# A change to a kernel

A Trainium2 kernel in raw Bass. Each change is traced through the code before it is run; then its result is given, and at the end why.

## The inputs

From the reference program:

~~~python
D_MODEL = 2048
BATCH = 1
SEQ = 256
DEPTH = 1
CHUNK = 64
Q_BLOCK = 128
ROPE_THETA = 10000.0
EPS = 1e-6
DA_HEADS = 8
DA_HEAD_DIM = 128
DA_V_DIM = 2 * DA_HEAD_DIM
DA_QK_WIDTH = DA_HEADS * 2 * DA_HEAD_DIM
DA_WIDTH = DA_HEADS * DA_V_DIM
RW_HEAD_DIM = 64
RW_HEADS = D_MODEL // RW_HEAD_DIM
RW_WIDTH = RW_HEADS * RW_HEAD_DIM
RW_DECAY_RANK = max(32, int(round(math.sqrt(D_MODEL) * 1.8 / 32)) * 32)
RW_AAA_RANK = max(32, int(round(math.sqrt(D_MODEL) * 1.8 / 32)) * 32)
RW_GATE_RANK = max(32, int(round(0.6 * D_MODEL ** 0.8 / 32)) * 32)
RW_GN_EPS = 1e-5 * RW_HEAD_DIM
RW_TOTAL = 3 * RW_WIDTH + RW_DECAY_RANK + RW_AAA_RANK + RW_GATE_RANK
D_FF = -(-8 * D_MODEL // (3 * 256)) * 256
OFF_DA_Q = 0
OFF_DA_K = OFF_DA_Q + DA_QK_WIDTH
OFF_DA_V = OFF_DA_K + DA_QK_WIDTH
OFF_RW = OFF_DA_V + DA_WIDTH
OFF_GATE = OFF_RW + RW_TOTAL
N_IN = OFF_GATE + 2 * D_MODEL
HEAD_DIM = 64
S5_CH = D_MODEL // 4
S5_GROUP = 16
S5_NG = S5_CH // S5_GROUP
S5_P = 64
NSA_KV = 4
def setup_inputs(seed=0):
    out = dict(first_inputs(seed))
    for name, value in second_inputs(seed + 1).items():
        if name != "x":
            out[name + "_2"] = value
    return out
def setup_inputs(seed=0):
    import zlib
    import numpy as np
    out = dict(_drawn_inputs(seed))
    spreads = {}
    factors = {'b_gate': 8.0,
     'rw_w_up': 4.356,
     'rw_k_k': 8.106,
     'rw_ln_b': 8.0,
     's5_lambda_re_2': 64.0,
     's5_lambda_im_2': 64.0,
     's5_log_dt_2': 64.0,
     's5_b_re_2': 64.0,
     's5_b_im_2': 64.0,
     's5_c_re_2': 64.0,
     's5_c_im_2': 64.0,
     's5_b_glu_2': 64.0,
     'nsa_cmp_pos_2': 35.389,
     'rel_bias_2': 6.234,
     'ffn_conv_b_2': 34.545,
     'ln_g_2': 8.275,
     'ln_b_2': 8.452}
    for name, (base, spread) in spreads.items():
        noise = np.random.default_rng([zlib.crc32(name.encode()), seed]).standard_normal(out[name].shape)
        drawn = base * np.exp(spread * noise) if base else spread * noise
        out[name] = __import__('jax').numpy.asarray(drawn.astype(out[name].dtype))
    for name, factor in factors.items():
        out[name] = (out[name] * factor).astype(out[name].dtype)
    return out
~~~

## The kernel

This version passes the check below. Parts that the changes do not touch are left out, as marked.

~~~python
import math
from contextlib import ExitStack
import numpy as np
import concourse.bass as bass
from concourse import mybir
F32 = mybir.dt.float32
ALU = mybir.AluOpType
ACT = mybir.ActivationFunctionType
AX = mybir.AxisListType
P = 128
D = 2048
T = 256
# ... lines 13 to 19 left out
RW_HEADS = 32
RW_TILES = RW_HEADS // 2
C = 64
NCH = T // C
# ... lines 24 to 54 left out
        slot += int(units * slots)
        bank += units
        store += units if name in STORED else 0
    return out, slot, store
# ... lines 59 to 70 stand in the diff
CONST_AT, _at = {}, 0
for _n, _w in CONSTS:
    CONST_AT[_n] = (_at, _at + _w)
    _at += _w
CONST_W = _at
# ... lines 76 to 79 left out
MISC_AT, _at = {}, 0
for _n, _w in MISC:
    MISC_AT[_n] = (_at, _at + _w)
    _at += _w
MISC_W = _at
def constants():
# ... lines 86 to 100 left out
    half = 64
    inv = np.float32(10000.0) ** (-np.arange(half, dtype=np.float32) / np.float32(half))
# ... lines 103 to 105 left out
    put("chunk_keep", (np.arange(T) % C != 0)[None, :].astype(np.float32))
# ... lines 107 to 112 left out
    kk, qq = i[:, None], np.arange(T)[None, :]
    put("past_mask", np.concatenate([kk < qq, (kk < qq)[:, 0:P]], 1))
# ... lines 115 to 118 left out
NSA_AT, _at = {}, 0
for _n, _w in NSA_CONSTS:
    NSA_AT[_n] = (_at, _at + _w)
    _at += _w
NSA_CONST_W = _at
# ... lines 124 to 142 left out
def build(nc, t_in, t_out):
    ctx = ExitStack()
    with ctx:
# ... lines 146 to 150 left out
        def sem(name):
            if name not in sems:
                sems[name] = ctx.enter_context(nc.semaphore(name))
            return sems[name]
# ... lines 155 to 159 left out
        arena = sb("arena", [P, ARENA])
        consts = sb("consts", [P, CONST_W])
        params = sb("params", [P, 16 * len(NORMS) + MISC_W])
        small = sb("small", [P, 64])
        psg = [ctx.enter_context(nc.psum_tensor(f"product_bank{i}", [P, 512], F32)) for i in range(4)]
        pm = [ctx.enter_context(nc.psum_tensor(f"mixer_bank{i}", [P, 512], F32)) for i in range(4)]
# ... lines 166 to 174 left out
        def carve(*widths, at=0):
            out = []
            for w in widths:
                out.append(arena[:, at:at + w])
                at += w
            assert at <= ARENA, at
            return out
        units = scratch("units", [N_STORED, P, 512])
        keep = scratch("rwkv_keep", [RW_TILES, P, KEEP_W])
        l_units = scratch("l_units", [P, C * C])
        m_units = scratch("m_units", [P, C * C])
        bias_rows = scratch("bias_rows", [16, 384])
        kc_dram = scratch("kc_dram", [4, C, 16])
# ... lines 188 to 230 left out
        def wait(eng, s, value):
            if not isinstance(value, int) or value > 0:
                eng.wait_ge(s, value)
        def products(pe, name, src, ready=None, count=1):
# ... lines 235 to 239 left out
            def unit(i, j):
# ... lines 241 to 243 left out
                for n in range(slots):
# ... lines 245 to 251 left out
                    for half in range(2):
                        for k in range(st.blocks):
                            kk = n * st.blocks + k
# ... lines 255 to 265 left out
        def quarters(pe, name, src, ready=None, count=1):
# ... lines 267 to 285 left out
        def unit_done(eng, st, i, j):
            slots, per_slot = int(max(1, st.slots)), max(1, int(1 / st.slots))
            eng.wait_ge(w_used, i * 4 * slots + st.slot + (j // per_slot + 1) * slots)
        def store_units(act, name):
            st = PLAN[name]
            def unit(i, j):
# ... lines 292 to 294 left out
                act.activation(ostage[:, o, :], psg[b][:, :], ACT.Copy).then_inc(bank_free[b], 1)
                act.wait_ge(bank_free[b], i + (st.bank + j) // 4 + 1)
                row = i * 4 + (st.store + j)
                act.dma_start(units[bass.ds(row, 1), :, :].rearrange("o p n -> p (o n)") if not isinstance(row, int)
                              else units[row, :, :], ostage[:, o, :]).then_inc(stored[o], 16)
            groups(act, st)(unit)
        def store_quarters(act, name):
            st = PLAN[name]
            for u in range(st.units):
# ... lines 304 to 309 left out
                act.activation(ostage[:, o, :], psg[b][:, :], ACT.Copy).then_inc(bank_free[b], 1)
# ... lines 311 to 313 left out
        def stage_stored(eng, name):
            st = PLAN[name]
            end = st.store + st.units
            for o in range(RING):
                wait(eng, stored[o], 16 * ((end - o + RING - 1) // RING))
        def load_inputs(pool):
# ... lines 320 to 322 left out
            pool.memset(small[:, 0:1], EPS)
            pool.memset(small[:, 1:2], DA_EPS)
            pool.memset(small[:, 2:3], GN_EPS)
            pool.memset(small[:, 3:4], LN_EPS)
            pool.memset(small[:, 4:5], math.pi / 2).then_inc(sem("small_set"), 1)
        eps_col = {EPS: 0, DA_EPS: 1, GN_EPS: 2}
        def norm_space():
            sq, r = carve(DB * T, T, at=11264)
            return sq.rearrange("p (b t) -> p b t", b=DB), r
        def bc_b(v):
            return v.unsqueeze(1).to_broadcast([P, DB, T])
        def bc_t(v):
            return v.unsqueeze(2).to_broadcast([P, DB, T])
        TURN = {n: k + 1 for k, n in enumerate(["mix_pre", "mix_post", "ffn_pre", "ffn_post", "norm1", "norm2", "norm3"])}
        def rms_act(act, tag, src, ready=None):
# ... lines 338 to 340 left out
            act.activation(sq, src, ACT.Square).then_inc(sem("norm_squares"), 1)
            act.wait_ge(sem("norm_sum"), TURN[tag])
            act.activation(r, pm[0][:, 0:T], ACT.Sqrt, bias=small[:, 0:1]).then_inc(sem("norm_root"), 1)
# ... lines 344 to 349 left out
        def rms_dve(dve, tag, src, gain, dst, add_to=None, done=None):
# ... lines 351 to 354 left out
            dve.tensor_tensor(dst, src, bc_b(r), ALU.mult)
            dve.drain()
            last = dve.tensor_tensor(dst, dst, bc_t(norm_param(gain)), ALU.mult)
            if add_to is not None:
                dve.drain()
                last = dve.tensor_tensor(add_to, add_to, dst, ALU.add)
            last.then_inc(sem(done), 1)
        def ln_act(act, n):
# ... lines 363 to 366 left out
            act.activation(r, pm[1][:, 0:T], ACT.Sqrt, bias=small[:, 3:4]).then_inc(sem("norm_root"), 1)
# ... lines 368 to 395 left out
        def into_y(act, name):
            st = PLAN[name]
            def unit(i, j):
                b = (st.bank + j) % 4
                unit_done(act, st, i, j)
                act.activation(yT[:, 2 * j:2 * j + 2, :], psg[b][:, :].rearrange("p (h t) -> p h t", h=2),
                               ACT.Copy).then_inc(bank_free[b], 1)
            for u in range(st.units):
# ... lines 404 to 419 stand in the diff
        def rw1_pool(pool):
            pool.memset(rwx[:, :, :, 0:1], 0.0).then_inc(sem("rw_prev_zero"), 1)
            stage_stored(pool, "lora")
            lo = PLAN["lora"].store
            pool.dma_start(arena[:, 4096:4096 + 512], units[lo, :, :]).then_inc(sem("lora_loaded"), 16)
            pool.dma_start(rw["gl"], units[lo + 1, :, :]).then_inc(sem("lora_loaded"), 16)
            for b in range(RW_TILES):
                s = b % 2
                if b >= 2:
                    pool.wait_ge(sem("rw1_tile_done"), b - 1)
                got = sem(f"rw1_in{s}")
                pool.dma_start(rwp[:, s, :], t_in["rw_pack"][b, :, :]).then_inc(got, 16)
                for c in range(3):
                    j = 16 * c + b
                    pool.dma_start(rwx[:, s, c, 1:257], rwkv_unit(j // 2)[:, (j % 2) * T:(j % 2) * T + T])\
                        .then_inc(got, 16)
# ... lines 436 to 442 stand in the diff
            dve.wait_ge(sem("params_loaded"), 16)
            for n, (buf, mu) in enumerate([(rw["wl"], "mu_wl"), (rw["al"], "mu_al"),
                                           (rw["gl"][:, 0:256], "mu_gl0"), (rw["gl"][:, 256:512], "mu_gl1")]):
# ... lines 446 to 448 left out
                dve.tensor_scalar(rw["d"][:, 0:1], buf[:, 0:1], -1.0, None, ALU.mult)
                dve.drain()
                last = dve.scalar_tensor_tensor(buf, rw["d"], misc(mu), buf, ALU.mult, ALU.add)
# ... lines 452 to 472 stand in the diff
                dve.tensor_scalar(rw["kp"], rw["a"], -1.0, pcol(s, "k_a"), ALU.add, ALU.mult)
                dve.drain()
                dve.tensor_tensor_scan(rw["cum"], const("chunk_keep"), rw["sg"], 0.0, ALU.mult, ALU.add)
                dve.scalar_tensor_tensor(rw["kp"], rw["kp"], 1.0, xk, ALU.add, ALU.mult)
                dve.drain()
                dve.tensor_tensor(rw["cumex"], rw["cum"], rw["sg"], ALU.subtract)
                dve.scalar_tensor_tensor(rw["rk"], xr, pcol(s, "r_k"), rw["kp"], ALU.mult, ALU.mult)\
                    .then_inc(sem("rw1_cum"), 1)
                dve.wait_ge(sem("rw1_norm"), b1)
                dve.tensor_scalar(rw["nrm"], rw["nrm"], 1e-12, None, ALU.max)
                dve.drain()
                dve.reciprocal(rw["nrm"], rw["nrm"])
                dve.drain()
                dve.tensor_tensor(rw["kk"], rw["kk"], rw["nrm"], ALU.mult)
# ... lines 487 to 514 stand in the diff
            act.activation(rw["gl"], rw["gl"], ACT.Sigmoid).then_inc(sem("lora_ready"), 1)
            def keep_tile(i, s):
                b1 = 2 * i + s + 1
# ... lines 518 to 547 stand in the diff
                act.wait_ge(sem("rw1_kk_sum"), b1)
                act.activation(rw["nrm"], pm[0][:, 0:256], ACT.Sqrt).then_inc(sem("rw1_norm"), 1)
                act.wait_ge(sem("rw1_cum"), b1)
                act.activation(rw["Pex"], rw["cumex"], ACT.Exp)
                act.activation(rw["Pin"], rw["cum"], ACT.Exp)
# ... lines 553 to 562 stand in the diff
                yield from tile(b // 2, b % 2)
        def rw1_pe(pe):
            pe.wait_ge(sem("lora_ready"), 1)
            def tile(i, s):
                b1 = 2 * i + s + 1
                pe.wait_ge(sem(f"rw1_in{s}"), 64 * i + 64)
                if not (isinstance(i, int) and i == 0 and s == 0):
                    pe.wait_ge(sem("rw1_rows"), b1 - 1)
                    pe.wait_ge(sem("rw1_tile_done"), b1 - 1)
                    pe.wait_ge(sem("rw1_bonus"), b1 - 1)
                pe.matmul(pm[3][:, 0:256], rwp[0:LORA, s, 0:P], rw["wl"][0:LORA, :], start=True, stop=True)
                pe.matmul(pm[3][:, 256:512], rwp[0:LORA, s, P:2 * P], rw["al"][0:LORA, :], start=True, stop=True)\
                    .then_inc(sem("rw1_lora_w"), 1)
                pe.matmul(pm[1][:, 0:256], rwp[:, s, 2 * P:3 * P], rw["gl"][:, 0:256], start=True, stop=False)
                pe.matmul(pm[1][:, 0:256], rwp[:, s, 3 * P:4 * P], rw["gl"][:, 256:512], start=False, stop=True)\
                    .then_inc(sem("rw1_lora_g"), 1)
                yield
                pe.wait_ge(sem("rw1_kk_sq"), b1)
                pe.matmul(pm[0][:, 0:256], const("head_ones"), rw["sq"], start=True, stop=True)\
                    .then_inc(sem("rw1_kk_sum"), 1)
                pe.wait_ge(sem("rw1_norm"), b1)
                pe.wait_ge(sem("rw1_cum"), b1)
                pe.matmul(pm[0][:, 256:512], const("head_ones"), rw["rk"], start=True, stop=True)\
# ... lines 586 to 592 stand in the diff
                            pe.wait_ge(sem("rw1_bonus"), b1)
                        out = pm[3][:, n * P:n * P + P] if n < 4 else pm[0][:, (n - 4) * P:(n - 4) * P + P]
                        mm = pe.transpose(out, src[:, half * P:half * P + P], const("identity"))
                mm.then_inc(sem("rw1_turned"), 1)
                for kind, src in enumerate([rw["Bt"], rw["Kt"]]):
                    for c in range(NCH):
                        for head in range(2):
# ... lines 600 to 606 stand in the diff
            for b in range(RW_TILES):
                yield from tile(b // 2, b % 2)
# ... lines 609 to 618 stand in the diff
            dve.drain()
            dve.memset(inv_M[:, 0:C * C:C + 1], 1.0)
            dve.wait_ge(sem("inv_in"), 16)
            dve.drain()
            for t in range(1, C):
                tmp = inv_tmp[:, 0:t * t].rearrange("p (c s) -> p c s", c=t)
                dve.tensor_tensor(tmp, M[:, 0:t, 0:t],
                                  L[:, 0:t, t:t + 1].rearrange("p s o -> p o s").to_broadcast([P, t, t]), ALU.mult)
                dve.drain()
                last = dve.reduce_sum(M[:, 0:t, t:t + 1], tmp, AX.X)
# ... lines 629 to 631 left out
        def inv_act(act):
            act.wait_ge(sem("inv_done"), 1)
            act.dma_start(m_units, inv_M).then_inc(sem("inv_stored"), 16)
        GT = 4
        r2_keep, r2_M, r2_X, r2_U, r2_S, r2_Y, r2_d, r2_sq = carve(
            GT * KEEP_W, GT * 256, 512, 512, 256, GT * 256, 512, 512, at=4096)
# ... lines 638 to 671 stand in the diff
                        for rows in (0, 1):
                            if rows:
                                pe.drain()
                            for r, quadrant, out, lhs, rhs in terms:
                                if r == rows:
                                    last = pe.matmul(out, lhs, rhs, start=quadrant not in seen, stop=True,
                                                     skip_group_check=True)
                                    seen.add(quadrant)
                        return last
                    terms = []
# ... lines 682 to 689 stand in the diff
                    for g, head in heads:
                        h, u = 2 * g + head, 2 * head + c // 2
                        mm = pe.matmul(pm[1][tb, h * 64:h * 64 + 64], r2m[tb, g, u, :],
                                       r2_X[tb, h * 64:h * 64 + 64], start=True, stop=True)
# ... lines 694 to 696 left out
                    for g, head in heads:
                        h, j = 2 * g + head, slice(64 * head, 64 * head + 64)
                        out = pm[3][j, g * 64:g * 64 + 64]
                        pe.matmul(out, row(0, g, head), r2_U[tb, h * 64:h * 64 + 64], start=True, stop=False)
                        mm = pe.matmul(out, row(1, g, head), row(2, g, head), start=False, stop=True)
                    mm.then_inc(sem("rw2_S_sum"), 1)
                    if k:
                        pe.wait_ge(sem("rw2_Y"), k)
                    terms = []
                    for g, head in heads:
# ... lines 707 to 715 stand in the diff
                    q = (GT // 2) * n + pair
                    pe.wait_ge(sem("rw2_Y"), NCH * (n + 1))
                    pe.matmul(pm[0][:, :], const("head_mean"), r2_Y[:, pair * 512:pair * 512 + 512], start=True, stop=True)\
# ... lines 719 to 723 left out
            for n in range(RW_TILES // GT):
                yield from group(n)
        def rw2_act(act):
            def group(n):
                for c in range(NCH):
                    k = NCH * n + c
                    tb = slice(64 * (c % 2), 64 * (c % 2) + 64)
                    act.wait_ge(sem("rw2_X_sum"), k + 1)
                    act.activation(r2_X[tb, :], pm[0][tb, :], ACT.Copy).then_inc(sem("rw2_X"), 1)
                    yield
                    act.wait_ge(sem("rw2_U_sum"), k + 1)
                    act.activation(r2_U[tb, :], pm[1][tb, :], ACT.Copy).then_inc(sem("rw2_U"), 1)
                    yield
                    act.wait_ge(sem("rw2_Y_sum"), k + 1)
                    if n and c == 0:
                        act.wait_ge(sem("rw2_group_done"), n)
                    act.activation(r2_Y.rearrange("p (g t) -> p g t", g=GT)[:, :, c * C:c * C + C],
                                   pm[2][:, 0:256].rearrange("p (g t) -> p g t", g=GT), ACT.Copy)\
                        .then_inc(sem("rw2_Y"), 1)
                    yield
                for pair in range(GT // 2):
                    q = (GT // 2) * n + pair
# ... lines 746 to 749 left out
                    act.activation(r2_sq, pm[1][:, :], ACT.Sqrt, bias=small[:, 2:3]).then_inc(sem("rw2_root"), 1)
                    yield
            for n in range(RW_TILES // GT):
# ... lines 753 to 759 stand in the diff
                for c in range(NCH):
                    k = NCH * n + c
                    dve.wait_ge(sem("rw2_S_sum"), k + 1)
                    if c == NCH - 1:
                        continue
                    S3 = r2_S.rearrange("p (g i) -> p g i", g=GT)
# ... lines 766 to 774 stand in the diff
                    dve.wait_ge(sem("rw2_mean"), q + 1)
                    if q:
                        dve.drain()
# ... lines 778 to 783 left out
                    for h in range(2):
                        g = 2 * pair + h
                        b = GT * n + g
                        d = r2_d[:, h * 256:h * 256 + 256]
# ... lines 788 to 796 stand in the diff
                yield from group(n)
        SB_AT, NSA_AT_HEAD, XA_AT = DA_HEADS, DA_HEADS + 8, DA_HEADS + 8 + 16
        NSA_SOFT_AT, XA_SOFT_AT = DA_HEADS, DA_HEADS + 16
        oaT = arena[:, 0:4096].rearrange("p (b t) -> p b t", b=DB)
        DA_AT = 12288
        (da_in, da_q, da_k, da_t, da_s, da_p, da_pt, da_sq, da_r, da_st) = carve(
            2 * 1536, 512, 512, 512, 768, 384, 384, 512, 256, 16, at=DA_AT)
        dain = da_in.rearrange("p (s c n) -> p s c n", s=2, c=3)
        LAM = small[:, 20:22]
        def da_pool(pool):
            stage_stored(pool, "v")
            for h in range(DA_HEADS):
                s = h % 2
# ... lines 810 to 816 stand in the diff
            pe.wait_ge(sem("lam_in"), 1)
            pe.wait_ge(sem("rw1_rows"), RW_TILES)
            pe.wait_ge(sem("rw1_tile_done"), RW_TILES)
            pe.matmul(pm[0][:, 0:2], const("ones"), da_st[:, 0:2], start=True, stop=True).then_inc(sem("lam_sum"), 1)
            pe.wait_ge(sem("lam_done"), 1)
            def head(i, s):
# ... lines 823 to 851 left out
                    .then_inc(sem("da_sq_sum"), 1)
                yield
                pe.wait_ge(sem("attn_head_done"), h1)
# ... lines 855 to 861 stand in the diff
            dve.drain()
            dve.tensor_scalar(LAM[:, 1:2], LAM[:, 0:1], -LAMBDA_INIT, None, ALU.add)
            dve.tensor_scalar(da_st[:, 14:16], misc("subln"), 1.0 - LAMBDA_INIT, None, ALU.mult)
            dve.drain().then_inc(sem("lam_done"), 1)
            def head(i, s):
# ... lines 867 to 869 left out
                two = lambda v: v.rearrange("p (m t) -> p m t", m=2)
                rep = lambda n: const(n).unsqueeze(1).to_broadcast([P, 2, T])
                dve.tensor_tensor(two(da_q), two(dain[:, s, 0, :]), rep("cos"), ALU.mult)
                dve.tensor_tensor(two(da_k), two(dain[:, s, 1, :]), rep("cos"), ALU.mult)
                dve.wait_ge(sem("da_rotated"), h1)
                dve.tensor_tensor(two(da_t), two(pm[0][:, :]), rep("sin"), ALU.mult)
                dve.tensor_tensor(two(da_sq), two(pm[1][:, :]), rep("sin"), ALU.mult)
# ... lines 877 to 881 left out
                S = da_s.rearrange("p (m n) -> p m n", m=2)
# ... lines 883 to 896 left out
                for qb, (a, z) in enumerate([(0, 256), (256, 384)]):
                    dve.tensor_scalar(da_t[:, a:z], S[:, 0, a:z], da_st[:, 8 + 2 * qb:9 + 2 * qb], None, ALU.mult)
                dve.drain()
                for qb, (a, z) in enumerate([(0, 256), (256, 384)]):
                    last = dve.scalar_tensor_tensor(da_p[:, a:z], S[:, 1, a:z], da_st[:, 12 + qb:13 + qb], da_t[:, a:z],
                                                    ALU.mult, ALU.add)
                last.then_inc(sem("attn_probs"), 1)
# ... lines 904 to 909 left out
                for e in range(2):
                    o = oaT[:, 2 * h + e, :] if isinstance(h, int) else \
                        arena[:, bass.ds(h * 512 + e * 256, 256)]
                    last = dve.scalar_tensor_tensor(o, pm[3][:, e * T:e * T + T], da_st[:, 14 + e:15 + e], da_r,
                                                    ALU.mult, ALU.mult)
                last.then_inc(sem("attn_head_done"), 1)
                yield
            for h in range(DA_HEADS):
                yield from head(h // 2, h % 2)
        def da_act(act):
            act.wait_ge(sem("lam_sum"), 1)
            act.activation(da_st[:, 2:4], pm[0][:, 0:2], ACT.Exp).then_inc(sem("lam_exp"), 1)
            def head(i, s):
# ... lines 923 to 925 left out
                S = da_s.rearrange("p (m n) -> p m n", m=2)
                for qb, (a, z) in enumerate([(0, 256), (256, 384)]):
# ... lines 928 to 934 left out
                act.activation(da_pt, pm[2][:, 0:384], ACT.Copy).then_inc(sem("attn_pt"), 1)
# ... lines 936 to 940 left out
                act.activation(da_r, pm[2][:, 0:256], ACT.Sqrt, scale=1.0 / 256, bias=small[:, 1:2])\
                    .then_inc(sem("da_root"), 1)
                yield
            for h in range(DA_HEADS):
                yield from head(h // 2, h % 2)
        gates = arena[:, 4096:4096 + 8192].rearrange("p (b t) -> p b t", b=32)
        mixT = hT[:, :, :]
        def gates_pool(pool):
            stage_stored(pool, "gates")
            pool.wait_ge(sem("rw2_group_done"), RW_TILES // GT)
# ... lines 951 to 954 left out
        def branch_a_act(act):
            st = PLAN["branch_a"]
            act.wait_ge(w_used, PLAN["gates"].slot + 16)
            for u in range(8):
# ... lines 959 to 963 left out
                act.activation(mixT[:, 2 * u:2 * u + 2, :], psg[b][:, :].rearrange("p (h t) -> p h t", h=2), ACT.Copy)\
# ... lines 965 to 967 left out
        def gates_dve(dve):
            b = params[:, 16 * NORMS.index("b_gate_a"):16 * NORMS.index("b_gate_a") + 32]
            for w in range(2):
                g = gates[:, 16 * w:16 * w + 16, :]
                dve.wait_ge(sem(f"gates_in{w}"), 128)
                dve.tensor_tensor(g, g, b[:, 16 * w:16 * w + 16].unsqueeze(2).to_broadcast([P, 16, T]), ALU.add)\
# ... lines 974 to 1009 left out
        def ffn_dve(dve):
            st = PLAN["ffn_in"]
            def unit(i, j):
# ... lines 1013 to 1015 left out
                dst = fT[:, u, :] if isinstance(u, int) else arena[:, bass.ds(u * T, T)]
# ... lines 1017 to 1073 left out
        def s5_dve(dve):
# ... lines 1075 to 1149 left out
            X = [s5_x[:, 256 * n:256 * n + 256] for n in range(8)]
# ... lines 1151 to 1155 left out
            for i in range(ST):
# ... lines 1157 to 1182 left out
                S = s5_t[:, 3072 + 512 * (i % 2):3072 + 512 * (i % 2) + 512]
# ... lines 1184 to 1197 left out
            for n in range(4):
                dve.wait_ge(sem("s5_glu"), n + 1)
                last = tt(hT[:, n, :], s5zT[:, n, :], s5yT[:, n, :], ALU.mult)
            last.then_inc(sem("s5_done"), 1)
            yield
        def s5_pe(pe):
# ... lines 1204 to 1212 left out
            def outputs(i):
# ... lines 1214 to 1217 left out
                S = s5_t[:, 3072 + 512 * (i % 2):3072 + 512 * (i % 2) + 512]
# ... lines 1219 to 1288 left out
        def sb_act(act):
            def output(h):
                r, b = slice(64 * (h % 2), 64 * (h % 2) + 64), h // 2
                act.wait_ge(sem("attn_out"), SB_AT + h + 1)
                act.activation(hT[r, 4 + b, :], pm[3][r, 0:256], ACT.Copy).then_inc(sem("attn_head_done"), 1)
# ... lines 1294 to 1333 left out
        at = 2048 + 2048 + 1024 + 2056 + 768 + 480 + 96 + NSA_CONST_W
# ... lines 1335 to 1350 left out
        def nsa_pool(pool):
# ... lines 1352 to 1358 left out
            for j in range(2):
                u = units[PLAN["nkc"].store + j, :, :]
                for par in range(2):
                    src = u[64 * par:64 * par + 64, :].rearrange("p (g t) -> p g t", g=2)
# ... lines 1363 to 1365 left out
                for par in range(2):
                    src = u[64 * par:64 * par + 64, :].rearrange("p (g t) -> p g t", g=2)
# ... lines 1368 to 1374 left out
            for h in range(NH):
                if h >= 2:
                    pool.wait_ge(sem("attn_scores"), NSA_AT_HEAD + h - 1)
                row = bias_rows[h, :]
# ... lines 1379 to 1460 left out
        def nsa_act(act):
# ... lines 1462 to 1488 left out
            for h in range(NH):
# ... lines 1490 to 1500 left out
                act.activation(hT[r, 8 + b, :], bank[0][r, 0:256], ACT.Copy).then_inc(sem("attn_head_done"), 1)
        def nsa_dve(dve):
# ... lines 1503 to 1513 left out
            for h in range(NH):
# ... lines 1515 to 1548 left out
                for qb in range(2):
                    v = n_cs[:, 16 * qb:16 * qb + 15]
                    last = dve.tensor_scalar(v, v, n_st[:, 28 + qb:29 + qb], None, ALU.mult)
                last.then_inc(sem("attn_probs"), 1)
# ... lines 1553 to 1555 left out
        def xa_pool(pool):
            stage_stored(pool, "xq")
            pool.wait_ge(sem("ln_done"), 1)
            for n in range(2):
                for dst, name in ((x_q, "xq"), (x_k, "mem_k"), (x_v, "mem_v")):
                    pool.dma_start(dst[:, 512 * n:512 * n + 512], units[PLAN[name].store + n, :, :]).then_inc(sem("xa_in"), 16)
# ... lines 1562 to 1581 left out
        def xa_act(act):
            sc = float(P) ** -0.5
            for h in range(XH):
# ... lines 1585 to 1590 left out
                act.activation(x_pt, pm[1][:, :], ACT.Copy).then_inc(sem("attn_pt"), 1)
                act.wait_ge(sem("attn_out"), XA_AT + h + 1)
                act.activation(xoT[:, h, :], pm[2][:, 0:T], ACT.Copy).then_inc(sem("attn_head_done"), 1)
        def xa_dve(dve):
            for h in range(XH):
# ... lines 1596 to 1602 left out
                for qb in range(2):
                    v = x_s[:, qb * T:qb * T + T]
                    last = dve.tensor_scalar(v, v, x_st[:, 4 + qb:5 + qb], None, ALU.mult)
                last.then_inc(sem("attn_probs"), 1)
# ... lines 1607 to 1632 left out
        def conv_dve(dve):
# ... lines 1634 to 1637 left out
            def unit(i, j):
# ... lines 1639 to 1643 left out
                U, V = cvu[:, j % 4, :, :], cvt[:, j % 2, :, :]
# ... lines 1645 to 1650 left out
                for h in range(2):
                    last = dve.scalar_tensor_tensor(V[:, h, :], U[:, h, 0:256], col(h, 0), V[:, h, :], ALU.mult, ALU.add)
# ... lines 1653 to 1655 left out
                dst = fT[:, u, :] if isinstance(u, int) else arena[:, bass.ds(u * T, T)]
# ... lines 1657 to 1788 left out
def slots_of(w, blocks, cols=256):
    rows, n = w.shape
# ... lines 1791 to 1847 left out
def lay_out(i):
# ... lines 1849 to 1863 left out
    mu = i["rw_mu"][0]
# ... lines 1865 to 1885 left out
    tiles = lambda w: w.reshape(w.shape[0], RW_TILES, P).transpose(1, 0, 2)
# ... lines 1887 to 1914 left out
~~~

## The check

Each version is built for the chip and then run in the instruction-level simulator with its race detector on. The run must end, and the outputs must be finite and agree with the reference within bounds. A version can fail by a data race, a semaphore race, a deadlock, NaN or inf, wrong values, a read of memory that it has not written, or a refusal by the build. The simulator fills memory that was never written with NaN and refuses most reads of bytes that still belong to an earlier tile. The race detector takes semaphore waits and drains, with what follows from them, as order. Queue order serves between TensorE's matmuls and transposes, except in the row-tile case below; on another engine it does not order a compute instruction's write after an earlier compute instruction's read, whatever the distance. It also counts as data races, when nothing orders them, two engines on one PSUM bank and 32-partition quadrant, reads included; two matmuls from different row tiles of one tiling mode into one bank and quadrant; and two Pool instructions in which different Q7 cores both read or both write the same 16 partitions, the cores being counted from each operand's start partition. A wait on an engine's compute instruction covers its earlier compute instructions. Most reads of SBUF or PSUM bytes last written under another tensor's name are refused, padding included.

## Change 1, to the kernel above

~~~diff
--- before.py
+++ after.py
@@ -59,12 +59,11 @@
 PLAN, N_SLOTS, N_STORED = plan()
 RW_PACK = ["mu_r", "mu_k", "mu_v", "w0", "a0", "k_k", "k_a", "r_k", "ln_w", "ln_b"]
 RW_PW = 4 * P + len(RW_PACK)
-KEEP = {"AR": 512, "rows": 768, "GK": 512, "GBR": 256, "bonus": 256, "g": 256, "PC": 4}
-KEEP_AT, _at = {}, 0
-for _n, _w in KEEP.items():
-    KEEP_AT[_n] = (_at, _at + _w)
-    _at += _w
-KEEP_W = _at
+HALF_AT = {"AR": 0, "rows": 256, "GK": 640, "GBR": 896}
+HALF_W = 1024
+KEEP_AT = {"bonus": (2 * HALF_W, 2 * HALF_W + T), "g": (2 * HALF_W + T, 2 * HALF_W + 2 * T),
+           "PC": (2 * HALF_W + 2 * T, 2 * HALF_W + 2 * T + NCH)}
+KEEP_W = KEEP_AT["PC"][1]
 CONSTS = [("identity", P), ("ones", P), ("ones_mean", P), ("head_ones", P), ("head_mean", P), ("rotate", P),
           ("cos", T), ("sin", T), ("chunk_keep", T), ("gram_mask", P), ("chunk_mask", 384),
           ("later", P), ("past_mask", 384)]
@@ -404,16 +403,22 @@
                 unit(0, u)
             act.drain().then_inc(sem("y_ready"), 1)
         rw = {}
-        (rw["wl"], rw["al"], rw["gl"], rw["pack"], rw["p"], rw["x"], rw["sg"], rw["a"], rw["g"], rw["kk"],
+        (rw["wl"], rw["al"], rw["gl"], rw["pack"], rw["p"], rw["x"], rw["sg"], rw["a"], rw["kk"],
          rw["sq"], rw["nrm"], rw["cum"], rw["cumex"], rw["Pex"], rw["Pin"], rw["Pinv"], rw["kka"], rw["Bt"],
-         rw["kp"], rw["Kt"], rw["AR"], rw["rk"], rw["bonus"], rw["rows"], rw["GB"], rw["GK"], rw["d"]) = carve(
-            256, 256, 512, 2 * RW_PW, 2 * 3 * 257, 768, 256, 256, 256, 256,
+         rw["kp"], rw["Kt"], rw["rk"], rw["d"], rw["keep1"], rw["L1"]) = carve(
+            256, 256, 512, 2 * RW_PW, 2 * 3 * 257, 768, 256, 256, 256,
             256, 256, 256, 256, 256, 256, 256, 256, 256,
-            256, 256, 512, 256, 256, 768, 512, 512, 256, at=4096)
+            256, 256, 256, 256, KEEP_W, 256, at=4096)
+        rw["keep0"], rw["L0"], rw["x1"] = carve(KEEP_W, 256, 768)
+        rw_keep = [rw["keep0"], rw["keep1"]]
+        rw_L = [rw["L0"], rw["L1"]]
+        rw_halves = [k[:, 0:2 * HALF_W].rearrange("p (h n) -> p h n", h=2) for k in rw_keep]
         rwp = rw["pack"].rearrange("p (s n) -> p s n", s=2)
         rwx = rw["p"].rearrange("p (s c n) -> p s c n", s=2, c=3)
-        PC_out = small[:, 8:12]
-        KEPT = 16 * 9
+        KEPT = 16 * 3
+        def all_kept(eng):
+            for s in range(2):
+                eng.wait_ge(sem(f"rw1_keeps{s}"), KEPT * RW_TILES // 2)
         def rwkv_unit(u):
             st = PLAN["rkv"]
             return units[st.store + u, :, :]
@@ -436,7 +441,7 @@
         def pcol(s, name):
             c = 4 * P + RW_PACK.index(name)
             return rwp[:, s, c:c + 1]
-        xr, xk, xv = (rw["x"][:, 256 * c:256 * c + 256] for c in range(3))
+        rw_x = [[x[:, 256 * c:256 * c + 256] for c in range(3)] for x in (rw["x"], rw["x1"])]
         def rw1_dve(dve):
             dve.wait_ge(sem("lora_loaded"), 32)
             dve.wait_ge(sem("consts_loaded"), 16)
@@ -452,21 +457,22 @@
             last.then_inc(sem("lora_mixed"), 1)
             dve.wait_ge(sem("rw_prev_zero"), 1)
             dve.wait_ge(sem("lora_ready"), 1)
-            def tile(i, s):
-                b1 = 2 * i + s + 1
-                dve.wait_ge(sem(f"rw1_in{s}"), 64 * i + 64)
-                if not (isinstance(i, int) and i == 0 and s == 0):
-                    dve.wait_ge(sem("rw1_keeps"), KEPT * (b1 - 1))
-                dx = rw["GB"]
-                for c, (x, mu) in enumerate([(xr, "mu_r"), (xk, "mu_k"), (xv, "mu_v")]):
-                    t = [rw["d"], rw["kka"], rw["kp"]][c]
+            def shift(b):
+                s = b % 2
+                dve.wait_ge(sem(f"rw1_in{s}"), 64 * (b // 2) + 64)
+                steps = list(zip(rw_x[s], ["mu_r", "mu_k", "mu_v"], [rw["d"], rw["kka"], rw["kp"]]))
+                for c, (x, mu, t) in enumerate(steps):
                     dve.tensor_tensor(t, rwx[:, s, c, 0:256], rwx[:, s, c, 1:257], ALU.subtract)
                 dve.drain()
-                for c, (x, mu) in enumerate([(xr, "mu_r"), (xk, "mu_k"), (xv, "mu_v")]):
-                    t = [rw["d"], rw["kka"], rw["kp"]][c]
-                    last = dve.scalar_tensor_tensor(x, t, pcol(s, mu), rwx[:, s, c, 1:257], ALU.mult, ALU.add)
-                dve.drain()
-                dve.tensor_scalar(rw["kk"], xk, pcol(s, "k_k"), None, ALU.mult).then_inc(sem("rw1_kk_raw"), 1)
+                for c, (x, mu, t) in enumerate(steps):
+                    dve.scalar_tensor_tensor(x, t, pcol(s, mu), rwx[:, s, c, 1:257], ALU.mult, ALU.add)
+                dve.drain()
+                dve.tensor_scalar(rw["kk"], rw_x[s][1], pcol(s, "k_k"), None, ALU.mult).then_inc(sem("rw1_kk_raw"), 1)
+            def tile(b, s):
+                b1 = b + 1
+                xr, xk, xv = rw_x[s]
+                if b >= 2:
+                    dve.wait_ge(sem(f"rw1_keeps{s}"), KEPT * (b // 2))
                 yield
                 dve.wait_ge(sem("rw1_sigmoids"), b1)
                 dve.tensor_scalar(rw["sg"], rw["sg"], -math.exp(-0.5), None, ALU.mult)
@@ -487,28 +493,40 @@
                 dve.drain()
                 dve.tensor_tensor(rw["kka"], rw["kk"], rw["a"], ALU.mult)
                 dve.wait_ge(sem("rw1_powers"), b1)
-                ar = rw["AR"].rearrange("p (c w t) -> p c w t", c=NCH, w=2)
-                v3 = lambda v: v.rearrange("p (c t) -> p c t", c=NCH)
-                dve.scalar_tensor_tensor(ar[:, :, 0, :], v3(rw["kk"]), -1.0, v3(rw["Pex"]), ALU.mult, ALU.mult)
-                dve.drain()
-                dve.tensor_tensor(ar[:, :, 1, :], v3(xr), v3(rw["Pin"]), ALU.mult)
+                dve.drain()
+                halves = rw_halves[s]
+                for half in range(2):
+                    ar = halves[:, half, 0:256].rearrange("p (c w t) -> p c w t", c=2, w=2)
+                    of_half = lambda v: v[:, half * P:half * P + P].rearrange("p (c t) -> p c t", c=2)
+                    dve.scalar_tensor_tensor(ar[:, :, 0, :], of_half(rw["kk"]), -1.0, of_half(rw["Pex"]),
+                                             ALU.mult, ALU.mult)
+                    dve.tensor_tensor(ar[:, :, 1, :], of_half(xr), of_half(rw["Pin"]), ALU.mult)
                 dve.tensor_tensor(rw["Bt"], rw["kka"], rw["Pinv"], ALU.mult)
                 dve.tensor_tensor(rw["Kt"], rw["kp"], rw["Pinv"], ALU.mult)
-                dve.tensor_copy(PC_out, rw["Pin"][:, C - 1:T:C]).then_inc(sem("rw1_operands"), 1)
-                yield
+                a, z = KEEP_AT["PC"]
+                dve.tensor_copy(rw_keep[s][:, a:z], rw["Pin"][:, C - 1:T:C])
+                dve.drain().then_inc(sem("rw1_operands"), 1)
+                yield
+                if b + 1 < RW_TILES:
+                    shift(b + 1)
                 dve.wait_ge(sem("rw1_bonus_sum"), b1)
-                dve.tensor_tensor(rw["bonus"], pm[0][:, 256:512], xv, ALU.mult).then_inc(sem("rw1_bonus"), 1)
+                a, z = KEEP_AT["bonus"]
+                dve.tensor_tensor(rw_keep[s][:, a:z], pm[0][:, 256:512], xv, ALU.mult).then_inc(sem("rw1_bonus"), 1)
                 dve.wait_ge(sem("rw1_grams"), b1)
                 m = const("gram_mask").unsqueeze(1).to_broadcast([P, 2, 128])
+                L = rw_L[s].rearrange("p (head h t) -> p head h t", head=2, h=2)
                 for head in range(2):
-                    for kind, dst in enumerate([rw["GB"], rw["GK"]]):
-                        two = lambda v: v.rearrange("p (u n) -> p u n", u=2)
-                        last = dve.tensor_tensor(two(dst[:, 256 * head:256 * head + 256]),
-                                                 two(pm[1 + head][:, 256 * kind:256 * kind + 256]), m, ALU.mult)
-                last.then_inc(sem("rw1_tile_done"), 1)
-                yield
+                    gb, gk = (pm[1 + head][:, 256 * kind:256 * kind + 256].rearrange("p (h n) -> p h n", h=2)
+                              for kind in range(2))
+                    at_k, at_b = HALF_AT["GK"] + 128 * head, HALF_AT["GBR"] + 64 * head
+                    dve.tensor_tensor(L[:, head, :, :], gb[:, :, 0:C], m[:, :, 0:C], ALU.mult)
+                    dve.tensor_tensor(halves[:, :, at_b:at_b + C], gb[:, :, C:2 * C], m[:, :, C:2 * C], ALU.mult)
+                    dve.tensor_tensor(halves[:, :, at_k:at_k + 128], gk, m, ALU.mult)
+                dve.drain().then_inc(sem("rw1_tile_done"), 1)
+                yield
+            shift(0)
             for b in range(RW_TILES):
-                yield from tile(b // 2, b % 2)
+                yield from tile(b, b % 2)
         def rw1_act(act):
             act.wait_ge(sem("lora_mixed"), 1)
             act.activation(rw["wl"], rw["wl"], ACT.Tanh)
@@ -518,30 +536,22 @@
                 act.wait_ge(sem("rw1_tile_done"), b1)
                 act.wait_ge(sem("rw1_rows"), b1)
                 row = 2 * i + s
-                dst = keep[row, :, :] if isinstance(i, int) else keep[bass.ds(row, 1), :, :].rearrange("o p n -> p (o n)")
-                for name, src in [("AR", rw["AR"]), ("rows", rw["rows"]), ("GK", rw["GK"]),
-                                  ("bonus", rw["bonus"]), ("g", rw["g"]), ("PC", PC_out)]:
-                    a, z = KEEP_AT[name]
-                    act.dma_start(dst[:, a:z], src).then_inc(sem("rw1_keeps"), 16)
-                a, z = KEEP_AT["GBR"]
-                gb = rw["GB"].rearrange("p (u w t) -> p u w t", u=4, w=2)
-                act.dma_start(dst[:, a:z].rearrange("p (u t) -> p u t", u=4), gb[:, :, 1, :]).then_inc(sem("rw1_keeps"), 16)
+                stored_ = sem(f"rw1_keeps{s}")
+                act.dma_start(keep[row, :, :], rw_keep[s]).then_inc(stored_, 16)
+                lu = l_units.rearrange("(b u par) (s t) -> b par s u t", u=4, par=2, s=C)
                 for par in range(2):
-                    base = 8 * row if isinstance(i, int) else 8 * row
-                    src = gb[64 * par:64 * par + 64, :, 0, :]
-                    lu = l_units.rearrange("(b u par) (s t) -> b par s u t", u=4, par=2, s=C)
-                    d = lu[row, par, :, :, :] if isinstance(i, int) else \
-                        lu[bass.ds(row, 1), par, :, :, :].rearrange("o s u t -> s (o u) t")
-                    act.dma_start(d, src).then_inc(sem("rw1_keeps"), 16)
+                    src = rw_L[s][64 * par:64 * par + 64, :].rearrange("p (u t) -> p u t", u=4)
+                    act.dma_start(lu[row, par, :, :, :], src).then_inc(stored_, 16)
             def tile(i, s):
                 b1 = 2 * i + s + 1
-                if b1 > 1:
-                    act.wait_ge(sem("rw1_keeps"), KEPT * (b1 - 1))
+                if i:
+                    act.wait_ge(sem(f"rw1_keeps{s}"), KEPT * i)
                 act.wait_ge(sem("rw1_lora_w"), b1)
                 act.activation(rw["sg"], pm[3][:, 0:256], ACT.Sigmoid, bias=pcol(s, "w0"))
                 act.activation(rw["a"], pm[3][:, 256:512], ACT.Sigmoid, bias=pcol(s, "a0"))
                 act.wait_ge(sem("rw1_lora_g"), b1)
-                act.activation(rw["g"], pm[1][:, 0:256], ACT.Copy).then_inc(sem("rw1_sigmoids"), 1)
+                a, z = KEEP_AT["g"]
+                act.activation(rw_keep[s][:, a:z], pm[1][:, 0:256], ACT.Copy).then_inc(sem("rw1_sigmoids"), 1)
                 act.wait_ge(sem("rw1_kk_raw"), b1)
                 act.activation(rw["sq"], rw["kk"], ACT.Square).then_inc(sem("rw1_kk_sq"), 1)
                 yield
@@ -553,10 +563,12 @@
                 act.activation(rw["Pinv"], rw["cum"], ACT.Exp, scale=-1.0).then_inc(sem("rw1_powers"), 1)
                 yield
                 act.wait_ge(sem("rw1_turned"), b1)
-                r = rw["rows"].rearrange("p (q n) -> p q n", q=6)
-                act.activation(r[:, 0:4, :], pm[3][:, 0:512].rearrange("p (q n) -> p q n", q=4), ACT.Copy)
-                act.activation(r[:, 4:6, :], pm[0][:, 0:256].rearrange("p (q n) -> p q n", q=2), ACT.Copy)\
-                    .then_inc(sem("rw1_rows"), 1)
+                at = HALF_AT["rows"]
+                r = rw_halves[s][:, :, at:at + 3 * P].rearrange("p h (q n) -> p q h n", q=3)
+                for q in range(2):
+                    act.activation(r[:, q, :, :], pm[3][:, 256 * q:256 * q + 256].rearrange("p (h n) -> p h n", h=2), ACT.Copy)
+                act.activation(r[:, 2, :, :], pm[0][:, 0:256].rearrange("p (h n) -> p h n", h=2), ACT.Copy)
+                act.drain().then_inc(sem("rw1_rows"), 1)
                 keep_tile(i, s)
                 yield
             for b in range(RW_TILES):
@@ -586,7 +598,7 @@
                     .then_inc(sem("rw1_bonus_sum"), 1)
                 yield
                 pe.wait_ge(sem("rw1_operands"), b1)
-                for q, src in enumerate([rw["Bt"], rw["Kt"], xv]):
+                for q, src in enumerate([rw["Bt"], rw["Kt"], rw_x[s][2]]):
                     for half in range(2):
                         n = 2 * q + half
                         if n == 4:
@@ -600,7 +612,8 @@
                             j = slice(64 * head, 64 * head + 64)
                             u = 2 * kind + c // 2
                             mm = pe.matmul(pm[1 + head][64 * (c % 2):64 * (c % 2) + 64, u * 128:u * 128 + 128],
-                                           src[j, c * C:c * C + C], rw["AR"][j, c * 128:c * 128 + 128],
+                                           src[j, c * C:c * C + C],
+                                           rw_halves[s][j, c // 2, c % 2 * 128:c % 2 * 128 + 128],
                                            start=True, stop=True)
                 mm.then_inc(sem("rw1_grams"), 1)
                 yield
@@ -609,10 +622,10 @@
         inv_L, inv_M = carve(C * C, C * C, at=4096)
         inv_tmp = yT[:, :, :].rearrange("p b t -> p (b t)")
         def inv_pool(pool):
-            pool.wait_ge(sem("rw1_keeps"), KEPT * RW_TILES)
+            all_kept(pool)
             pool.dma_start(inv_L, l_units).then_inc(sem("inv_in"), 16)
         def inv_dve(dve):
-            dve.wait_ge(sem("rw1_keeps"), KEPT * RW_TILES)
+            all_kept(dve)
             L = inv_L.rearrange("p (s t) -> p s t", s=C)
             M = inv_M.rearrange("p (c t) -> p c t", c=C)
             dve.memset(inv_M, 0.0)
@@ -638,34 +651,49 @@
         r2k = r2_keep.rearrange("p (g n) -> p g n", g=GT)
         r2m = r2_M.rearrange("p (g u t) -> p g u t", g=GT, u=4)
         obT = yT
-        def kept(name, g):
+        r2_halves = r2k[:, :, 0:2 * HALF_W].rearrange("p g (h n) -> p g h n", h=2)
+        r2_PC = small[:, 24:24 + 2 * GT * NCH].rearrange("p (s g c) -> p s g c", s=2, g=GT)
+        def kept(name, g, c, at, width):
+            a = HALF_AT[name] + at
+            return r2_halves[:, g, c // 2, a:a + width]
+        def kept_all(name, g):
             a, z = KEEP_AT[name]
             return r2k[:, g, a:z]
         def rw2_pool(pool):
             pool.wait_ge(sem("inv_stored"), 16)
             pool.wait_ge(sem("attn_head_done"), DA_HEADS)
+            mu = m_units.rearrange("(b h u par) (s t) -> b par u s h t", u=2, par=2, h=2, s=C)
             for n in range(RW_TILES // GT):
+                tiles = keep[GT * n:GT * n + GT, :, :].rearrange("g p n -> p g n")
+                for half in range(2):
+                    if n:
+                        pool.wait_ge(sem("rw2_Y_sum"), NCH * (n - 1) + 2 * half + 2)
+                    got = sem(f"rw2_in{half}")
+                    pool.dma_start(r2_halves[:, :, half, :], tiles[:, :, half * HALF_W:half * HALF_W + HALF_W])\
+                        .then_inc(got, 16)
+                    if half == 0:
+                        a, z = KEEP_AT["PC"]
+                        pool.dma_start(r2_PC[:, n % 2, :, :], tiles[:, :, a:z]).then_inc(got, 16)
+                    for g in range(GT):
+                        for par in range(2):
+                            pool.dma_start(r2m[64 * par:64 * par + 64, g, half:4:2, :], mu[GT * n + g, par, half, :, :, :])\
+                                .then_inc(got, 16)
                 if n:
                     pool.wait_ge(sem("rw2_group_done"), n)
-                for g in range(GT):
-                    b = GT * n + g
-                    pool.dma_start(r2k[:, g, :], keep[b, :, :]).then_inc(sem("rw2_in"), 16)
-                    for par in range(2):
-                        mu = m_units.rearrange("(b u par) (s t) -> b par s u t", u=4, par=2, s=C)
-                        pool.dma_start(r2m[64 * par:64 * par + 64, g, :, :], mu[b, par, :, :, :])\
-                            .then_inc(sem("rw2_in"), 16)
-        def rw2_steps(n):
-            return 16 * 3 * GT * (n + 1)
+                pool.dma_start(r2k[:, :, 2 * HALF_W:2 * HALF_W + 2 * T], tiles[:, :, 2 * HALF_W:2 * HALF_W + 2 * T])\
+                    .then_inc(sem("rw2_in_all"), 16)
+        def rw2_loads(half, n):
+            return 16 * (2 * GT + 2 - half) * (n + 1)
         def rw2_pe(pe):
             def group(n):
-                pe.wait_ge(sem("rw2_in"), rw2_steps(n))
                 for c in range(NCH):
+                    if c % 2 == 0:
+                        pe.wait_ge(sem(f"rw2_in{c // 2}"), rw2_loads(c // 2, n))
                     k = NCH * n + c
                     tb = slice(64 * (c % 2), 64 * (c % 2) + 64)
                     pe.wait_ge(sem("rw2_S"), k + 1)
                     par = c % 2
-                    row = lambda q, g, head: kept("rows", g)[tb, q * 256 + (c // 2) * P + 64 * head:
-                                                            q * 256 + (c // 2) * P + 64 * head + 64]
+                    row = lambda q, g, head: kept("rows", g, c, q * P + 64 * head, 64)[tb, :]
                     heads = [(g, head) for g in range(GT) for head in range(2)]
                     def by_rows(terms):
                         seen = set()
@@ -682,8 +710,8 @@
                     for g, head in heads:
                         h, j, u = 2 * g + head, slice(64 * head, 64 * head + 64), 2 * head + c // 2
                         out = pm[0][tb, h * 64:h * 64 + 64]
-                        terms.append((head, par, out, kept("AR", g)[j, c * 128:c * 128 + 64], r2_S[j, g * 64:g * 64 + 64]))
-                        terms.append((par, par, out, kept("GK", g)[tb, u * 128:u * 128 + 64], row(2, g, head)))
+                        terms.append((head, par, out, kept("AR", g, c, par * 128, 64)[j, :], r2_S[j, g * 64:g * 64 + 64]))
+                        terms.append((par, par, out, kept("GK", g, c, head * 128, 64)[tb, :], row(2, g, head)))
                     by_rows(terms).then_inc(sem("rw2_X_sum"), 1)
                     yield
                     pe.wait_ge(sem("rw2_X"), k + 1)
@@ -707,9 +735,9 @@
                         h, j, u = 2 * g + head, slice(64 * head, 64 * head + 64), 2 * head + c // 2
                         out = pm[2][j, g * 64:g * 64 + 64]
                         terms.append((head, head, out, r2_S[j, g * 64:g * 64 + 64],
-                                      kept("AR", g)[j, c * 128 + 64:c * 128 + 128]))
-                        terms.append((par, head, out, r2_U[tb, h * 64:h * 64 + 64], kept("GBR", g)[tb, u * 64:u * 64 + 64]))
-                        terms.append((par, head, out, row(2, g, head), kept("GK", g)[tb, u * 128 + 64:u * 128 + 128]))
+                                      kept("AR", g, c, par * 128 + 64, 64)[j, :]))
+                        terms.append((par, head, out, r2_U[tb, h * 64:h * 64 + 64], kept("GBR", g, c, head * 64, 64)[tb, :]))
+                        terms.append((par, head, out, row(2, g, head), kept("GK", g, c, head * 128 + 64, 64)[tb, :]))
                     by_rows(terms).then_inc(sem("rw2_Y_sum"), 1)
                     yield
                 for pair in range(GT // 2):
@@ -753,7 +781,7 @@
                 yield from group(n)
         def rw2_dve(dve):
             def group(n):
-                dve.wait_ge(sem("rw2_in"), rw2_steps(n))
+                dve.wait_ge(sem("rw2_in0"), rw2_loads(0, n))
                 if n:
                     dve.wait_ge(sem("rw2_Y_sum"), NCH * n)
                 dve.memset(r2_S, 0.0).then_inc(sem("rw2_S"), 1)
@@ -766,9 +794,9 @@
                     dve.wait_ge(sem("rw2_Y_sum"), k + 1)
                     dve.tensor_tensor(S3, S3, pm[3][:, 0:256].rearrange("p (g i) -> p g i", g=GT), ALU.add)
                     dve.drain()
-                    a, z = KEEP_AT["PC"]
-                    dve.tensor_tensor(S3, S3, r2k[:, :, a + c:a + c + 1].to_broadcast([P, GT, 64]), ALU.mult)\
+                    dve.tensor_tensor(S3, S3, r2_PC[:, n % 2, :, c:c + 1].to_broadcast([P, GT, 64]), ALU.mult)\
                         .then_inc(sem("rw2_S"), 1)
+                dve.wait_ge(sem("rw2_in_all"), 16 * (n + 1))
                 for pair in range(GT // 2):
                     q = (GT // 2) * n + pair
                     y = r2_Y[:, pair * 512:pair * 512 + 512]
@@ -788,9 +816,9 @@
                         dve.tensor_scalar(d, d, norm_param("ln_w")[:, b:b + 1], norm_param("ln_b")[:, b:b + 1],
                                           ALU.mult, ALU.add)
                         dve.drain()
-                        dve.tensor_tensor(d, d, kept("bonus", g), ALU.add)
+                        dve.tensor_tensor(d, d, kept_all("bonus", g), ALU.add)
                         dve.drain()
-                        last = dve.tensor_tensor(obT[:, b, :], d, kept("g", g), ALU.mult)
+                        last = dve.tensor_tensor(obT[:, b, :], d, kept_all("g", g), ALU.mult)
                 last.then_inc(sem("rw2_group_done"), 1)
                 yield
             for n in range(RW_TILES // GT):
@@ -810,7 +838,7 @@
                 if h >= 2:
                     pool.wait_ge(sem("attn_head_done"), h - 1)
                 elif h == 0:
-                    pool.wait_ge(sem("rw1_keeps"), KEPT * RW_TILES)
+                    all_kept(pool)
                 for c, row in enumerate([PLAN["qk"].store + h, PLAN["qk"].store + 8 + h, PLAN["v"].store + h]):
                     pool.dma_start(dain[:, s, c, :], units[row, :, :]).then_inc(sem(f"da_in{s}"), 16)
         def da_pe(pe):
@@ -855,7 +883,7 @@
             for h in range(DA_HEADS):
                 yield from head(h // 2, h % 2)
         def da_dve(dve):
-            dve.wait_ge(sem("rw1_keeps"), KEPT * RW_TILES)
+            all_kept(dve)
             dve.tensor_tensor(da_st[:, 0:2], misc("lam_q"), misc("lam_k"), ALU.mult).then_inc(sem("lam_in"), 1)
             dve.wait_ge(sem("lam_exp"), 1)
             dve.tensor_tensor(LAM[:, 0:1], da_st[:, 3:4], da_st[:, 2:3], ALU.subtract)
~~~

### Trace

1. The hunks in order.
   - KEEP layout: two halves of 1024 columns (AR 0, rows 256, GK 640, GBR 896), then bonus, g, PC. KEEP_W = 2048+512+4 = 2564.
   - Carve: staging `rw["keep0"]`, `rw["L0"]`, `rw["x1"]` at arena 0; `keep1`, `L1` at the end. KEPT becomes 48; `all_kept` is added.
   - DVE rw1: `shift(b+1)` is pulled into tile b, x is doubled, waits go per parity.
   - ACT rw1: three stores per tile on `rw1_keeps{s}`; g and rows are written into staging.
   - PE rw1: xv and AR come from slot s.
   - inv and da: waits become `all_kept`.
   - rw2: loads by half on `rw2_in0`, `rw2_in1`, `rw2_in_all`; PC goes into `small[:, 24:56]`.

2. Space. The carve at 4096 has 24 names and 24 widths. `d` sits at 12314, `keep1` at 12570 to 15134, `L1` to 15390. The low carve ends at 2564+256+768 = 3588, below `inv_L` at 4096. The norm scratch already reaches 15616 and da reaches 19216, so the arena holds it. The old sum was 512+768+512+256+256+256+4 = 2564, so `r2_keep` keeps its size. `small` is 64 wide and 24+32 = 56.

3. Who else uses arena 0:3588 during rw1? The printed user is `oaT`, written by `da_dve` behind `all_kept`. The arena's earlier use, and any other user of small 24:56, would stand in left-out lines, so nothing is concluded from them.

4. Is every staging byte written before `act.dma_start(keep[row, :, :], rw_keep[s])`? AR: c=2, w=2, t=64 gives 0:256. Rows: 3*128 gives 256:640. GK: 640+128*head gives 640:896. GBR: 896+64*head gives 896:1024. Both halves get them through `halves[:, :, ...]`. Bonus and g add 256 each and PC 4. `keep_tile` waits `rw1_tile_done` (on a DVE drain) and `rw1_rows` (on an ACT drain, which also covers g). The DMA reads complete bytes.

5. Reuse of staging. Tile 2 (s=0): DVE waits `rw1_keeps0` ≥ 48*1, and ACT waits 48*1 before writing g. Tile 0 issued one keep store and two L stores, 48. Tile 15 waits `rw1_keeps1` ≥ 336, and `all_kept` waits 48*16//2 = 384 = 8*48. Can a tile's own stores meet its wait early? They need that tile's `rw1_tile_done`, which DVE issues after the wait. The Trainium skill's DMA page warns about two DMAs in flight on one semaphore; here each threshold is the full total of everything issued so far on that parity.

6. `shift(b+1)` inside tile b, with b=5. It waits `rw1_in0` ≥ 64*3+64 = 256. Pool issues tile 6 after `rw1_tile_done` ≥ 5, which is tile 4's end and already reached, so there is no cycle. For b=15 the shift is skipped. Tile 1's load has no wait.

7. What does that shift overwrite? It writes d, kka, kp, kk and `rw_x[0]`. Tile 5's reads of kka, kp and kk on DVE precede `dve.drain().then_inc(sem("rw1_operands"), 1)`. ACT's Square read of kk precedes `rw1_norm`, on which DVE waited. `rw_x[0]` was last read for tile 4 by PE's transposes, which precede `rw1_grams`=5, on which DVE waited, and by DVE's bonus multiply, before tile 4's drain. Tile 5's xv lies in the other buffer for both PE and bonus.

8. Do the shift's own results reach their readers? The x writes are followed by a drain, then kk raw with `rw1_kk_raw`. Tile 6 rewrites kk only after `rw1_norm`, and ACT got there through `rw1_kk_raw`. The temp kp is read before the shift's drain, so tile 6's kp write follows in order.

9. ACT lost its wait for all earlier keeps. Could it overwrite sg or a while DVE reads them for tile b-1? `rw1_lora_w` ≥ b1 requires PE past `rw1_tile_done` ≥ b1-1, and ACT waited for that in `keep_tile` too. sg, a, sq and nrm are covered. Bt, Kt and rk are rewritten by DVE after `rw1_grams` and `rw1_bonus_sum` of the previous tile.

10. PSUM. PE's n ≥ 4 transposes into `pm[0]` wait `rw1_bonus`, so the delayed bonus read does not meet them. ACT reads `pm[3]` and `pm[0]` while PE writes grams into `pm[1]`, `pm[2]`. The grams' row tiles still go by head into different banks.

11. Layout of L. `rw_L` is (head h t), so u = 2*head + half, matching `l_units` index 8b+2u+par. In rw2 the m view `(b h u par)` gives 8b+4h+2u+par with h=head and u=half. The destination `half:4:2` names half and half+2, that is 2*head+half. PE reads `r2m[tb, g, u, :]` with u = 2*head + c//2. The values land where they are read. ACT's rows use n=2q+half from `pm[3]`/`pm[0]`, matching `kept("rows", ..., q*P + 64*head)`.

12. AR in rw2: c=3 gives half 1, offset 128; +64 selects the r part. GK at head*128 (+64) and GBR at head*64 match the DVE writes.

13. rw2 counts. Half 0: 1+1+8 = 10 DMAs, 160; the formula is 16*(8+2). Half 1: 9, 144. Group 1 half 0 goes out after `rw2_Y_sum` ≥ 2, half 1 after ≥ 4; group 3 after 10 and 12. Each group's X, U, S and Y matmuls for a chunk precede its `rw2_Y_sum`, so the half is free. Y_sum ≥ 2 also implies PE and DVE passed their `rw2_in0` ≥ 160 waits, since `rw2_S` ≥ 2 is needed. No increment of a later group fills an earlier count.

14. Does PE starting group 1 before group 0's group norm ends become possible, now that its load wait no longer implies `rw2_group_done`? PE still waits `rw2_S` ≥ 5, from the memset DVE issues after group 0's `rw2_group_done`. `pm[0]` mean reads and ACT's root read of `pm[1]` are behind it. ACT's `r2_Y` write keeps its own group_done wait.

15. PC slot n%2: group 2 overwrites slot 0 after Y_sum ≥ 6, which needs `rw2_S` ≥ 6, after all of group 0's PC reads. Group 3 needs 10, past group 1's. Bonus and g reload only after `rw2_group_done` ≥ n, and DVE waits `rw2_in_all` ≥ 16(n+1). Pool's wait for group_done 1 depends only on loads already issued, so there is no cycle. r2k columns 2560:2564 are not loaded and not read.

16. inv and da start behind `all_kept`, and PE's and DVE's last rw1 reads precede those stores. `rw2_pool` still waits `inv_stored` and `attn_head_done` ≥ 8 before writing over inv and da space.

17. Weighing: no fault stands in the printed lines. The riskiest new access is `shift(b+1)` writing kk, kka, kp and the other x while tile b is in flight. It is closed by the drain on `rw1_operands`, by `rw1_norm` and by the earlier `rw1_grams` wait. The early half loads are closed by the `rw2_Y_sum` thresholds. What remains is left-out use of arena 0:3588 or small 24:56. The forecast is a pass.

Verdict before the run: it passes the check (chance of passing: 86 in 100).

### Result

The version passed the check.

## Why change 1 passed

A near version failed with a data race:

~~~text
RaceCondition: Single-core race (core 0)
READ(arena) without proper synchronization with prior op WRITE(arena) which is DVE instruction #32, but this READ is only synchronized with DVE instructions through #31.
Prior Instruction I-9549 : DVE TensorTensor out=[dt.float32@arena_set+11034:[[19328, 128], [1, 256]]] in=[dt.float32@arena_set+8986:[[19328, 128], [1, 256]], dt.float32@arena_set+8730:[[19328, 128], [1, 256]]] op=AluOpType.mult 
Current Instruction I-9555 : DVE TensorTensor out=[dt.float32@arena_set+11290:[[19328, 128], [1, 256]]] in=[dt.float32@arena_set+11034:[[19328, 128], [1, 256]], dt.float32@arena_set+10778:[[19328, 128], [1, 256]]] op=AluOpType.mult 
~~~

From that version to this one:

~~~diff
--- before.py
+++ after.py
@@ -494,4 +494,5 @@
                 dve.tensor_tensor(rw["kka"], rw["kk"], rw["a"], ALU.mult)
                 dve.wait_ge(sem("rw1_powers"), b1)
+                dve.drain()
                 halves = rw_halves[s]
                 for half in range(2):
~~~

The easiest place to break is the Vector chain in `rw1_dve`. It writes `rw["kka"]` with `dve.tensor_tensor(rw["kka"], rw["kk"], rw["a"], ALU.mult)` and later reads it in the multiply into `rw["Bt"]`. In the kernel before the change, the drain between the two `ar` operations also lay between that write and that read. The change rewrites the `ar` operations per half and removes that drain. In its place a `dve.drain()` stands right after `dve.wait_ge(sem("rw1_powers"), b1)`.

The near version lacks only this line. By the carve, its message names `kka` (11034) written from `kk` (8986) and `a` (8730), then read with `Pinv` (10778) into `Bt` (11290). The read is synchronized only through DVE #31, while the write is #32. The `rw1_powers` wait cannot help: ACT raises it after `rw1_cum`, which DVE signals before it writes `kka`.

The deciding rule comes from the check and the message: off TensorE, a same-engine read after write needs a wait or a drain, and queue order does not serve. The Trainium skill's Vector page also says that a same-engine read-after-write is not safe by itself. It also reports that one intervening Vector operation removed the stale read, and four `ar` operations lie between here, so harm from the near version on the chip is unclear (not run).

The trace in hindsight. The forecast was right, but the trace never tested the line that the near version lacks. The hunk removes a drain between the `ar` operations and adds one after the `rw1_powers` wait, and no step follows `kka` from its write to the read into `Bt`. Step 7 treats `kka` only as something that `shift(b+1)` overwrites, closed by the drain on `rw1_operands`. Step 17 names that shift as the riskiest access.

The recounts hold: 24 carve names, 3588, 15390, 384, 160 and 144, `small` up to 56. 

Steps 3 and 17 left the earlier use of arena 0:3588 and small 24:56 to left-out lines. The pass settles those doubts for the simulator.

To carry over. When a rewrite of a Vector sequence removes or moves a drain, list every write before its old place whose bytes are read or written after it, and every read before it whose bytes are written after it, including operands of neighbouring operations such as `kka` into `Bt`, and find the drain or wait that now separates each pair.
